# A change to a kernel

A Trainium2 kernel in raw Bass. Each change is traced through the code before it is run; then its result is given, and at the end why.

## The inputs

From the reference program:

~~~python
D_MODEL = 1024
BATCH = 1
SEQ = 256
DEPTH = 2
BLOCK = 128
EPS = 1e-6
NEG = -1e30
MLA_HEADS = 8
MLA_Q_RANK = 256
MLA_KV_RANK = 128
MLA_NOPE = 64
MLA_ROPE = 32
MLA_V = 64
MLA_WIDTH = MLA_HEADS * MLA_V
ROPE_THETA = 10000.0
SWA_HEADS = 8
SWA_KV_HEADS = 2
SWA_GROUP = SWA_HEADS // SWA_KV_HEADS
SWA_HEAD_DIM = 64
SWA_WINDOW = 128
SWA_WIDTH = SWA_HEADS * SWA_HEAD_DIM
SWA_KV_WIDTH = SWA_KV_HEADS * SWA_HEAD_DIM
DIFF_HEADS = 4
DIFF_HEAD_DIM = 64
DIFF_WIDTH = DIFF_HEADS * 2 * DIFF_HEAD_DIM
REL_BUCKETS = 32
REL_MAX_DIST = 128
REL_HEADS = SWA_HEADS + DIFF_HEADS
N_BRANCH = 3
IN_SPLITS = (MLA_Q_RANK, MLA_KV_RANK, MLA_ROPE, MLA_WIDTH,
             SWA_WIDTH, SWA_KV_WIDTH, SWA_KV_WIDTH, SWA_WIDTH,
             DIFF_WIDTH, DIFF_WIDTH, DIFF_WIDTH, DIFF_WIDTH,
             N_BRANCH * D_MODEL)
IN_COLS = sum(IN_SPLITS)
DEPTH_2 = 1
GRID_W = 64
CTX_LEN = 256
NA_HEAD_DIM = 64
N_NA_HEADS = (D_MODEL // 2) // NA_HEAD_DIM
NA_WIN_H = 8
NA_WIN_W = 16
def setup_inputs(seed=0):
    out = dict(first_inputs(seed))
    for name, value in second_inputs(seed + 1).items():
        if name != "x":
            out[name + "_2"] = value
    return out
def setup_inputs(seed=0):
    import zlib
    import numpy as np
    out = dict(_drawn_inputs(seed))
    spreads = {}
    factors = {'g_q': 2.696, 'sink': 8.0, 'g_post2_2': 4.34, 'na_rpb_2': 7.704}
    for name, (base, spread) in spreads.items():
        noise = np.random.default_rng([zlib.crc32(name.encode()), seed]).standard_normal(out[name].shape)
        drawn = base * np.exp(spread * noise) if base else spread * noise
        out[name] = jnp.asarray(drawn.astype(out[name].dtype))
    for name, factor in factors.items():
        out[name] = (out[name] * factor).astype(out[name].dtype)
    return out
~~~

## The kernel

This version passes the check below. Parts that the changes do not touch are left out, as marked.

~~~python
from contextlib import ExitStack
import math
import numpy as np
import concourse.bass as bass
from concourse import mybir
ALU = mybir.AluOpType
ACT = mybir.ActivationFunctionType
F32 = mybir.dt.float32
U32 = mybir.dt.uint32
AX_X = mybir.AxisListType.X
P = 128
D = 1024
S = 256
KT = D // P
TT = S // P
# ... lines 16 to 25 left out
QK = NOPE + ROPE
# ... lines 27 to 29 left out
RING = 6
MRING = 13
# ... lines 32 to 58 left out
def layer_jobs():
    jobs = []
# ... lines 61 to 95 left out
JOBS = layer_jobs()
NJOB = len(JOBS)
# ... lines 98 to 127 left out
WHOLE = (0, 1, 2, 3)
def share(jobs, first, last, parts, t):
# ... lines 130 to 135 left out
    mine = {}
# ... lines 137 to 147 left out
    kind, h, _ = UNITS[u]
# ... lines 149 to 169 left out
def shape_constants():
# ... lines 171 to 197 left out
        later[name] = np.concatenate([head, head]).astype(np.float32)
    i = np.arange(P)
    block = (i[:, None] // 32) == (i[None, :] // 32)
# ... lines 201 to 207 stand in the diff
    later["iota"] = np.broadcast_to(np.arange(S, dtype=np.float32), (P, S))
    spread = np.zeros((P, 16, 32), np.float32)
    for e in range(16):
# ... lines 211 to 214 left out
for _set in range(2):
# ... lines 216 to 219 left out
    NCONST.append(_o)
# ... lines 221 to 246 left out
class Signal:
    def __init__(self, sem, per=0, base=0):
        self.sem, self.per, self.base, self.l, self.n = sem, per, base, 0, 0
    def enter(self, l):
        self.l, self.n = l, 0
    def at(self, l, k):
        assert not isinstance(l, int) or l * self.per + k + self.base > 0, "a wait that has nothing to wait for"
        assert isinstance(l, int) or k + self.base > 0, "a wait that may be against zero"
        return l * self.per + k + self.base
    def up(self):
        self.n += 1
        return 1
    def last(self):
        return self.at(self.l, self.n)
NA_H, HG_H, CH = 8, 4, 32
# ... lines 262 to 265 left out
def second_loads():
    loads = []
    for name in ORDER2:
        for r in (0, 512):
            loads.append(("w_in_2", r, 4, IN2[name], 512))
        for m in MODS_AFTER.get(name, ()):
            for r in (0, 512):
                loads.append(("w_mods", r, 4, 512 * m, 512))
    for c in range(2):
        for r in (0, 512):
            loads.append(("w_out_2", r, 4, 512 * c, 512))
    return loads
LOADS2 = second_loads()
SCAN_MODS = ((("mod", 0), ("mod", 1)), (("modT2", 0), ("mod", 2), ("modT2", 1), ("mod", 3)),
             (("modT2", 2), ("mod", 4), ("modT2", 3), ("mod", 5)), (("modT2", 4), ("modT2", 5)))
def second_jobs():
    jobs = [("xT2", i, ()) for i in range(4)] + [("cT", i, ()) for i in range(4)]
    jobs += [("gate2", i, ()) for i in range(3)]
# ... lines 284 to 291 left out
    for n in range(2):
        jobs.append(("tq", n, i["qn"]))
    for n in range(2):
        jobs.append(("tk", n, i["kn"]))
    for n in range(2):
        jobs.append(("tkc", n, i["kn"]))
    jobs += [("rq", n, ()) for n in range(2)] + [("rk", n, ()) for n in range(2)]
    jobs += [("nv", n, i["vn"]) for n in range(4)]
    jobs += [("tqh", n, i["qh"]) for n in range(2)]
    for z in ("zf", "zb"):
        jobs += [(z, n, i[z]) for n in range(4)]
    jobs += [("gh", n, i["gh"]) for n in range(2)]
# ... lines 304 to 315 stand in the diff
        jobs += [("wo2", 2 * c + t, (out_load + 2 * c, out_load + 2 * c + 1)) for t in range(2)]
    jobs += [("xT3", i, ()) for i in range(4)]
    return jobs
JOBS2 = second_jobs()
JOB2 = {(j[0], j[1]): n for n, j in enumerate(JOBS2)}
LAST2 = {i: n for n, j in enumerate(JOBS2) for i in j[2]}
FILL2, AFTER_FILL2 = JOB2["tqh", 0], JOB2["ih", 0]
# ... lines 323 to 330 left out
def chunk_at(d, p):
    return p if d == 0 else (7 - p if p < 8 else 23 - p)
NE, CAP, FF = 16, 32, 2752
# ... lines 334 to 338 left out
def expert_loads():
    loads, used, n = [], [], 0
    for e in range(NE):
        for kt in range(8):
            n += kt < 7
            for kind in ("gate", "up"):
                loads.append((e, kind, kt))
# ... lines 346 to 353 left out
    for n, (_, kind, i) in enumerate(loads):
# ... lines 355 to 360 left out
def blocks_kernel(nc, A, out):
    scr_t5 = nc.dram_tensor("t5_rows", (12, 32, REL), F32, kind="Internal").ap()
    scr_na = nc.dram_tensor("na_rows", (120, 4096), F32, kind="Internal").ap()
    with ExitStack() as ctx:
        arena = ctx.enter_context(nc.sbuf_tensor("arena", [P, 53200], F32))
        psum = ctx.enter_context(nc.psum_tensor("banks", [P, 8, 512], F32))
        def sem(name):
            return ctx.enter_context(nc.semaphore(name))
        mark = [0]
        def take(n, at=None):
# ... lines 371 to 384 left out
        xn = take(TT * D)
# ... lines 386 to 402 left out
        e0 = mark[0]
# ... lines 404 to 419 left out
        def view(t, a, b):
            return t.rearrange("p (a b) -> p a b", a=a, b=b)
# ... lines 422 to 446 left out
        bank = [psum[:, i, :] for i in range(BANKS)]
        SB = [psum[:, 3, :], psum[:, 4, :]]
# ... lines 449 to 451 left out
        job_done = Signal(sem("product_done"), NJOB)
        bank_read = [Signal(sem(f"bank_read{i}"), NJOB // BANKS, 1 + PRE // BANKS) for i in range(BANKS)]
# ... lines 454 to 493 left out
        def leave(name):
            for s_ in by_engine[name]:
                if s_.per and s_ is not job_done:
                    assert s_.n == s_.per, (s_.sem.name if hasattr(s_.sem, "name") else s_, name, s_.n, s_.per)
        def made(l, j):
            return (l + 1) * NJOB + j + 1
        def reader(j):
            return bank_read[j % BANKS].sem
        def free(l, j):
            return bank_read[j % BANKS].at(l, j // BANKS)
        def taken(l, j):
            return bank_read[j % BANKS].at(l, j // BANKS + 1)
# ... lines 506 to 512 left out
        def _(sp):
# ... lines 514 to 516 left out
            for i in range(MOD_LOADS):
                if i >= RING:
                    sp.wait_ge(job_done.sem, made(0, FIRST_MODS.index(("ada", (i - RING) // 2)) - PRE))
                s_ = i % RING
                src = A["w_mods"][0, 512 * (i % 2):512 * (i % 2) + 512, 512 * (i // 2):512 * (i // 2) + 512]
                sp.dma_start(view(ring[:, s_, :], 4, 512), src.rearrange("(k p) c -> p k c", p=P)).then_inc(ring_full[s_], 16)
            with sp.Fori(0, LAYERS) as l:
                for i, (name, r, k, c0, w) in enumerate(LOADS):
# ... lines 525 to 528 left out
                    s_ = i % RING
                    sp.dma_start(view(ring[:, s_, 0:k * w], k, w), dram(name, l, r, k, c0, w)).then_inc(ring_full[s_], 16)
        @block.tensor
        def _(pe):
# ... lines 533 to 558 left out
            with pe.Fori(0, LAYERS) as l:
# ... lines 560 to 578 left out
                def job(j, quarters=WHOLE):
# ... lines 580 to 672 left out
                def scores(u):
                    if u >= 2:
                        pe.wait_ge(exp_done.sem, exp_done.at(l, u))
                    for t in range(2):
                        a = slice(t * P, t * P + P)
                        for i in range(2):
                            kind, h, c = UNITS[u + i]
                            r = slice(64 * i, 64 * i + 64)
                            if kind == "swa":
                                q_, k_ = qbv[r, h // 2, a], kbv[r, (h // 4) ^ i, :]
                            elif kind == "diff":
                                q_, k_ = qcv[r, h, a], kcv[r, h, :]
                            else:
                                q_, k_ = qav[0:QK, h, a], kav[0:QK, h, :]
# ... lines 687 to 923 left out
        def _(dve):
# ... lines 925 to 945 left out
            with dve.Fori(0, LAYERS) as l:
# ... lines 947 to 979 left out
                nc.vector.tensor_tensor(lam[:, 4:5], lam[:, 3:4], lam[:, 2:3], ALU.subtract).then_inc(v_own.sem, v_own.up())
                dve.wait_ge(v_own.sem, v_own.last())
                nc.vector.tensor_scalar(lam[:, 4:5], lam[:, 4:5], L("laminit", 0, 1), None, ALU.subtract).then_inc(v_own.sem, v_own.up())
# ... lines 983 to 992 left out
                dve.wait_ge(job_done.sem, made(l, j))
# ... lines 994 to 996 left out
                R = slice(NOPE, QK)
                cos, sin = C("cos32")[R], C("sin32")[R]
                j = JOB_OF["rotk", 0]
                dve.wait_ge(job_done.sem, made(l, j))
# ... lines 1001 to 1004 left out
                nc.vector.tensor_tensor(kav[R, :, :], th[R, 0:S].unsqueeze(1).to_broadcast([ROPE, 8, S]),
                                        th[R, 512:512 + S].unsqueeze(1).to_broadcast([ROPE, 8, S]), ALU.add).then_inc(reader(j), 1)
                dve.wait_ge(reader(j), taken(l, j))
                for kind, n, _ in MIDDLE:
# ... lines 1009 to 1011 left out
                    dve.wait_ge(job_done.sem, made(l, j))
# ... lines 1013 to 1016 left out
                    q_ = qav[R, 2 * n:2 * n + 2, :]
# ... lines 1018 to 1020 left out
                    nc.vector.tensor_tensor(q_, q_, two(cos), ALU.mult).then_inc(v_own.sem, v_own.up())
                    dve.wait_ge(v_own.sem, v_own.last())
                    nc.vector.tensor_tensor(q_, q_, tmp, ALU.add).then_inc(reader(j), 1)
                    dve.wait_ge(reader(j), taken(l, j))
# ... lines 1025 to 1080 left out
                for t in range(TICKS):
# ... lines 1082 to 1094 left out
                    for j in fill_jobs(t):
                        kind, n, _ = JOBS[j]
                        if kind == "modT":
                            dve.wait_ge(job_done.sem, made(l, j))
# ... lines 1099 to 1104 left out
                    if t - 1 in TURN:
                        m, full = tile_of(t - 1)
                        if full:
                            dve.wait_ge(reader(JOB_OF["z", m // 2]), taken(l, JOB_OF["z", m // 2]))
# ... lines 1109 to 1118 left out
                for n in range(12):
                    j = JOB_OF["wo", n]
                    br, i2 = divmod(n, 4)
                    dve.wait_ge(job_done.sem, made(l, j))
                    if n == 0:
                        for i in range(12):
                            dve.wait_ge(reader(JOB_OF["g", i]), taken(l, JOB_OF["g", i]))
# ... lines 1126 to 1129 left out
                    else:
                        nc.vector.scalar_tensor_tensor(th[:, 0:512], gsl, 1.0, bank[j % BANKS], ALU.add, ALU.mult).then_inc(v_own.sem, v_own.up())
                        dve.wait_ge(v_own.sem, v_own.last())
                        dve.wait_ge(reader(JOB_OF["wo", n - 4]), taken(l, JOB_OF["wo", n - 4]))
                        nc.vector.tensor_tensor(hT[:, a], hT[:, a], th[:, 0:512], ALU.add).then_inc(reader(j), 1)
                        dve.wait_ge(reader(j), taken(l, j))
                for n in range(4):
                    j = JOB_OF["wout", n]
                    c, t = divmod(n, 2)
                    dve.wait_ge(job_done.sem, made(l, j))
# ... lines 1140 to 1154 left out
        def at(a, n):
            return arena[:, a:a + n]
# ... lines 1157 to 1162 left out
        GH = qcT
# ... lines 1164 to 1170 left out
        vna = take2(2048)
        nab = take2(4096)
        EZ = take2(4096)
        qh = take2(1024)
        assert m2[0] <= b2 + 14848 - 162
# ... lines 1176 to 1189 stand in the diff
        hcTv, cxv, mixv = view(hcT, 8, S), view(cx, 2, D), view(mix, 8, S)
        hT3v = view(hT3, 8, S)
        vnav, Vnv, GHv = view(vna, 4, 512), view(Vn, 4, 512), view(GH, 2, 512)
        nabv = nab.rearrange("p (t h k) -> p t h k", t=2, h=8)
# ... lines 1194 to 1202 stand in the diff
        sm2 = take(160, at=b2 + 14848 - 162)
        ss4 = s4
        AB1 = [sm2[:, 64:80], sm2[:, 80:96]]
        AB2 = sm2[:, 96:112]
# ... lines 1207 to 1209 left out
        dec = small[:, 8:136].rearrange("p (d h c) -> p d h c", d=2, h=4)
        own2, oa2 = Signal(sem("vector_step_2")), Signal(sem("scalar_step_2"))
        cx_in, row_in, cst2_in, nab_in = sem("context_in"), sem("gate_rows_in"), sem("tables_2_in"), sem("window_bias_in")
        row3_in, wr_in = sem("gate_rows_3_in"), sem("router_weights_in")
        sq2, ms2, rs2 = Signal(sem("squares_2")), Signal(sem("mean_square_2")), Signal(sem("inverse_root_2"))
        xn2 = Signal(sem("normalised_2"))
        cols2 = Signal(sem("modulation_columns_2"))
        lbx = Signal(sem("bound_exps"))
        lbs = Signal(sem("bound_shifted"))
        s2, mx2, ex2, pn2 = (Signal(sem(n)) for n in ("scores_2", "maximum_2", "exp_2", "probs_2"))
# ... lines 1220 to 1228 stand in the diff
        def bank2(j):
            return bank[j % BANKS]
        @block.sync
        def _(sp):
            for i, (name, r, k, c0, w) in enumerate(LOADS2):
                if i < RING:
                    sp.wait_ge(job_done.sem, L2 * NJOB + LAST_USER[i - RING + NLOAD] + 1)
                else:
                    sp.wait_ge(job_done.sem, (L2 + 1) * NJOB + LAST2[i - RING] + 1)
                s_ = i % RING
                src = A[name][LAYERS + 1 if name == "w_mods" else 0, r:r + k * P, c0:c0 + w].rearrange("(k p) c -> p k c", p=P)
                sp.dma_start(view(ring[:, s_, 0:k * w], k, w), src).then_inc(ring_full[s_], 16)
        @block.tensor
        def _(pe):
# ... lines 1243 to 1249 left out
            def job(j, quarters=WHOLE):
                kind, n, loads = JOBS2[j]
                b = bank2(j)
                if 0 in quarters:
                    pe.wait_ge(reader(j), free(L2, j))
# ... lines 1255 to 1259 left out
                elif kind == "modT2":
                    pe.wait_ge(reader(JOB2["mod", n]), taken(L2, JOB2["mod", n]))
# ... lines 1262 to 1264 left out
                elif kind in ("gate2", "gate3"):
                    if kind == "gate3" and n == 0:
                        pe.wait_ge(reader(JOB2["modT2", 5]), taken(L2, JOB2["modT2", 5]))
# ... lines 1268 to 1277 left out
                elif kind in ("tq", "tk", "tkc", "tqh") or (kind in ("zf", "zb")):
                    ctx_ = kind == "tkc" or (kind in ("zf", "zb") and n < 2)
                    if kind == "tq" and n == 0:
                        for jj in range(JOB2["xT2", 3] - 2, JOB2["xT2", 3] + 1):
                            pe.wait_ge(reader(jj), taken(L2, jj))
                    rhs = hcTv if ctx_ else hTv
                    for q_ in quarters:
                        i = q_ // 2
                        for kt in range(4 * (q_ % 2), 4 * (q_ % 2) + 4):
# ... lines 1287 to 1289 left out
                elif kind in ("rq", "rk"):
                    src = qT2 if kind == "rq" else rawk
                    pe.wait_ge(reader(JOB2["tq" if kind == "rq" else "tk", n]), taken(L2, JOB2["tq" if kind == "rq" else "tk", n]))
                    mm = pe.matmul(b, C("rot128"), src[:, 512 * n:512 * n + 512], start=True, stop=True)
                elif kind in ("nv", "ih", "gh"):
# ... lines 1295 to 1298 left out
                elif kind == "A":
                    d, t = divmod(n, 2)
                    pe.wait_ge(qk2.sem, qk2.at(0, d + 1))
                    for h in range(4):
                        a = slice(t * P, t * P + P)
                        mm = pe.matmul(b[:, h * P:h * P + P], KDv[d][:, h, a], QDv[d][:, h, a], start=True, stop=True)
                elif kind == "kkT":
                    h, d = divmod(n, 2)
                    if n == 0:
# ... lines 1308 to 1322 stand in the diff
                        for t in range(2):
                            mm = pe.transpose(b[:, i * S + t * P:i * S + t * P + P],
                                              HGv[:, t, (2 * n + i) * P:(2 * n + i) * P + P], ident)
                elif kind == "wo2":
                    c, t = divmod(n, 2)
                    if n == 0:
                        pe.wait_ge(reader(JOB2["oT", 0]), taken(L2, JOB2["oT", 0]))
                        pe.wait_ge(reader(JOB2["oT", 1]), taken(L2, JOB2["oT", 1]))
# ... lines 1331 to 1337 left out
            for j in range(FILL2):
                job(j)
            for j in range(FILL2 - BANKS, FILL2):
                pe.wait_ge(reader(j), taken(L2, j))
            for t in range(TICKS2):
                if t < UNITS2 and t % 2 == 0:
                    if t >= 2:
                        pe.wait_ge(mx2.sem, mx2.at(0, t))
                    for c, (q_, k_) in enumerate(((qR2v, kr2v), (qT2v, kc2v))):
                        for i in range(2):
                            h, q = unit2(t + i)
                            r = slice(64 * i, 64 * i + 64)
                            mm = pe.matmul(SB[i][:, S * c:S * c + S], q_[r, h // 2, q * P:q * P + P], k_[r, h // 2, :],
# ... lines 1351 to 1361 left out
                for j, quarters in fill2_shares(t):
                    job(j, quarters)
                if t >= 1 and t % 2 == 0:
# ... lines 1365 to 1368 left out
                    for k in range(4):
                        for i in range(2):
                            u = t - 2 + i
                            h, q = unit2(u)
                            mm = pe.matmul(OBv[64 * i:64 * i + 64, m % 2, q * P:q * P + P], vnav[:, (k + 2) % 4, h * 64:h * 64 + 64],
# ... lines 1374 to 1379 stand in the diff
            for k in range(4):
                pe.wait_ge(reader(JOB2["ih", k]), taken(L2, JOB2["ih", k]))
            for k in range(4):
                pe.wait_ge(reader(JOB2["A", k]), taken(L2, JOB2["A", k]))
            for d in range(2):
                for t in range(2):
                    for h in range(4):
# ... lines 1387 to 1409 stand in the diff
                job(j)
        @block.scalar
        def _(act):
            act.wait_ge(x_done.sem, x_done.at(LAYERS, 0))
            act.dma_start(cxv, A["ctx_2"][0].rearrange("(t p) d -> p t d", p=P)).then_inc(cx_in, 16)
            act.dma_start(G1, A["g_post1_2"].to_broadcast([P, D])).then_inc(row_in, 16)
            act.dma_start(E[:, 0:D], A["b_mod_2"][:, 2 * D:3 * D].to_broadcast([P, D])).then_inc(row_in, 16)
            act.dma_start(cst2, A["consts2"]).then_inc(cst2_in, 16)
# ... lines 1418 to 1424 left out
            def out_job(j, outp, inp, func=ACT.Copy, **kw):
                act.wait_ge(job_done.sem, made(L2, j))
                nc.scalar.activation(outp, inp, func, **kw).then_inc(reader(j), 1)
            def modulated(kind, i, dst, ab):
                j = JOB2[kind, i]
                b = bank2(j)
                act.wait_ge(job_done.sem, made(L2, j))
# ... lines 1432 to 1441 left out
            nc.scalar.activation(lb[:, 0:8], lb[:, 0:8], ACT.Exp).then_inc(lbx.sem, lbx.up())
# ... lines 1443 to 1451 left out
            for t in range(TICKS2):
                if t < UNITS2:
                    act.wait_ge(mx2.sem, mx2.at(0, t + 1))
                    nc.scalar.activation(Ev[:, t % 3, :], Ev[:, t % 3, :], ACT.Exp, bias=nm2[:, t % 3:t % 3 + 1],
                                         accum_out=dn2[:, t % 3:t % 3 + 1]).then_inc(ex2.sem, ex2.up())
                if t >= 1:
# ... lines 1458 to 1461 left out
                    nc.scalar.copy(pTv[:, u % 2, :], TB).then_inc(pt2.sem, pt2.up())
                for j in fill2(t):
                    kind, n, _ = JOBS2[j]
                    b = bank2(j)
                    if kind == "tqh":
                        out_job(j, qh[:, 512 * n:512 * n + 512], b)
                    elif kind in ("zf", "zb"):
                        dst = EZv[:, int(kind == "zb"), 2 * (n % 2):2 * (n % 2) + 2, S * (n // 2):S * (n // 2) + S]
                        act.wait_ge(job_done.sem, made(L2, j))
                        nc.scalar.activation(dst, view(b, 2, S), ACT.Exp, scale=-1.0).then_inc(reader(j), 1)
# ... lines 1472 to 1476 left out
            def values_job(n):
                out_job(JOB2["ih", n], Vnv[:, n, :], bank2(JOB2["ih", n]))
            values_job(0)
            for d in range(2):
                act.wait_ge(bx2.sem, bx2.at(0, d + 1))
# ... lines 1482 to 1502 stand in the diff
            act.wait_ge(job_done.sem, made(L2, JOB2["modT2", 5]))
            act.dma_start(G2, A["g_post2_2"].to_broadcast([P, D])).then_inc(row3_in, 16)
            act.wait_ge(in2.sem, in2.at(0, 8))
            act.dma_start(wr, A["w_router_2"][0].rearrange("(k p) e -> p k e", p=P)).then_inc(wr_in, 16)
            for t in range(2):
                nc.scalar.activation(th[:, 512 * t:512 * t + 512], OT[t], ACT.Square).then_inc(sq2.sem, sq2.up())
            for n in range(2):
                j = JOB2["oT", n]
                out_job(j, mix[:, 1024 + 512 * n:1024 + 512 * n + 512], bank2(j))
            for n in range(4):
                j = JOB2["wo2", n]
                c, t = divmod(n, 2)
                act.wait_ge(reader(j), taken(L2, j))
# ... lines 1516 to 1528 left out
        def _(pool):
# ... lines 1530 to 1534 left out
            pool.wait_ge(cx_in, 16)
            for t in range(2):
                for rq in range(2):
                    for h in range(NA_H):
# ... lines 1539 to 1556 stand in the diff
            nc.gpsimd.tensor_tensor(rsn[:, 4:8], msn[:, 4:8], half[:, 0:4], ALU.pow).then_inc(rs2.sem, rs2.up())
            for k in (5, 6):
                pool.wait_ge(ms2.sem, ms2.at(0, k))
                nc.gpsimd.tensor_tensor(rsn[:, 0:2], msn[:, 0:2], half[:, 0:2], ALU.pow).then_inc(rs2.sem, rs2.up())
        @block.vector
        def _(dve):
# ... lines 1563 to 1565 left out
            nc.vector.tensor_tensor(lb[:, 0:4], l0, lb[:, 16:20], ALU.subtract)
            nc.vector.tensor_tensor(lb[:, 4:8], l1, lb[:, 16:20], ALU.subtract).then_inc(lbs.sem, lbs.up())
# ... lines 1568 to 1572 left out
            for k in range(BANKS):
                dve.wait_ge(reader(k), free(L2, k))
# ... lines 1575 to 1586 left out
            for kind, dst, ab in (("xT2", hTv, AB1[0]), ("cT", hcTv, AB1[1])):
                for i in (1, 3):
                    j = JOB2[kind, i]
                    b = bank2(j)
                    dve.wait_ge(job_done.sem, made(L2, j))
# ... lines 1592 to 1597 left out
            def spread_gate(kind, g_, r_):
                for n in range(3):
                    j = JOB2[kind, n]
                    a = slice(3 * P * n, min(D, 3 * P * n + 3 * P))
                    dve.wait_ge(job_done.sem, made(L2, j))
                    nc.vector.tensor_tensor(r_[:, a], bank2(j)[:, 0:a.stop - a.start], r_[:, a], ALU.add).then_inc(own2.sem, own2.up())
# ... lines 1604 to 1615 left out
            for n in range(2):
                j = JOB2["tkc", n]
                dve.wait_ge(job_done.sem, made(L2, j))
                nc.vector.tensor_copy(kc2[:, 512 * n:512 * n + 512], bank2(j)).then_inc(reader(j), 1)
            two = lambda a: a.unsqueeze(1).to_broadcast([P, 2, S])
            for kind in ("rq", "rk"):
                for n in range(2):
                    j = JOB2[kind, n]
                    dve.wait_ge(job_done.sem, made(L2, j))
                    tmp = view(th[:, 0:512], 2, S)
                    nc.vector.tensor_tensor(tmp, view(bank2(j), 2, S), two(C("sinna")), ALU.mult).then_inc(own2.sem, own2.up())
                    dve.wait_ge(own2.sem, own2.last())
                    if kind == "rq":
                        q_ = qR2v[:, 2 * n:2 * n + 2, :]
                        nc.vector.tensor_tensor(q_, qT2v[:, 2 * n:2 * n + 2, :], two(C("cosna")), ALU.mult).then_inc(own2.sem, own2.up())
                        dve.wait_ge(own2.sem, own2.last())
                        nc.vector.tensor_tensor(q_, q_, tmp, ALU.add).then_inc(reader(j), 1)
# ... lines 1633 to 1637 left out
                    dve.wait_ge(reader(j), taken(L2, j))
            dve.wait_ge(nab_in, 16 * 32)
            for t in range(TICKS2):
                if t < UNITS2:
# ... lines 1642 to 1647 left out
                    nc.vector.tensor_scalar(Ev[:, i, S:2 * S], SB[t % 2][:, S:2 * S], 0.125, None, ALU.mult).then_inc(own2.sem, own2.up())
# ... lines 1649 to 1658 left out
                for j in fill2(t):
                    kind, n, _ = JOBS2[j]
                    if kind in ("zf", "zb"):
                        dve.wait_ge(reader(j), taken(L2, j))
# ... lines 1663 to 1673 left out
                    elif kind == "gh":
                        dve.wait_ge(reader(j), taken(L2, j))
                        nc.vector.scalar_tensor_tensor(view(GHv[:, n, :], 4, P), view(GHv[:, n, :], 4, P), 1.0,
                                                       V("hgn").unsqueeze(1).to_broadcast([P, 4, P]), ALU.add, ALU.mult).then_inc(own2.sem, own2.up())
                if t >= 1 and (t - 1) % 4 == 3:
                    dve.wait_ge(pv2.sem, pv2.at(0, t))
                    nc.vector.tensor_copy(mixv[:, m, :], OBv[:, m % 2, :]).then_inc(or2.sem, or2.up())
# ... lines 1681 to 1692 stand in the diff
                                                       ALU.mult, ALU.add)
# ... lines 1694 to 1704 stand in the diff
                nc.vector.tensor_tensor(KDv[d], KDv[d], view(Kb2[d], 4, 512)[:, :, S:], ALU.mult)
                nc.vector.tensor_tensor(KK[d], KK[d], Kb2[d], ALU.mult).then_inc(qk2.sem, qk2.up())
            for k in range(4):
                j = JOB2["A", k]
                dve.wait_ge(job_done.sem, made(L2, j))
# ... lines 1710 to 1742 stand in the diff
                        dve.wait_ge(job_done.sem, made(L2, j))
                        nc.vector.tensor_reduce(mcv[:, 4 * n:4 * n + 4, :], partial_rows(bank2(j)), AX_X,
                                                ALU.add).then_inc(reader(j), 1)
# ... lines 1746 to 1750 left out
            for t in range(2):
# ... lines 1752 to 1754 left out
                for h in range(4):
                    a = slice(h * P, h * P + P)
# ... lines 1757 to 1759 left out
            for n in (4, 5):
                dve.wait_ge(reader(JOB2["modT2", n]), taken(L2, JOB2["modT2", n]))
# ... lines 1762 to 1765 left out
            dve.wait_ge(row3_in, 32)
            spread_gate("gate3", G2, xn[:, 0:D])
            for n in range(4):
                j = JOB2["wo2", n]
                c, t = divmod(n, 2)
                dve.wait_ge(job_done.sem, made(L2, j))
                nc.vector.tensor_copy(xnv[:, t, 512 * c:512 * c + 512], bank2(j)).then_inc(reader(j), 1)
# ... lines 1773 to 1788 left out
            for i in (1, 3):
                j = JOB2["xT3", i]
                b = bank2(j)
                dve.wait_ge(job_done.sem, made(L2, j))
# ... lines 1793 to 1830 left out
        def _(sp):
            for n, (e, kind, i) in enumerate(MLOADS):
                if n == 0:
                    sp.wait_ge(in2.sem, in2.at(0, 2 * HG_H))
                elif n == 6:
                    sp.wait_ge(job_done.sem, made(L2, JOB2["oT", 1]))
                elif n == 7:
                    sp.wait_ge(job_done.sem, made(L2, JOB2["wo2", 3]))
# ... lines 1839 to 1844 left out
                s_ = n % MRING
                if kind == "down":
                    w_ = A["w_down_2"][0, e]
                    if i < 10:
                        hf, i2 = divmod(i, 5)
                        r0 = hf * HALF + 2 * P * i2
                        sp.dma_start(mslot[s_][:, 0:2 * D], w_[r0:r0 + 2 * P, :].rearrange("(p k) c -> p (k c)", k=2)).then_inc(moe_full[s_], 16)
                    else:
                        sp.dma_start(mslot[s_][:, 0:D], w_[LAST:HALF, :]).then_inc(moe_full[s_], 16)
                        sp.dma_start(mslot[s_][:, D:D + 512],
                                     w_[FF - 64:FF, :].rearrange("r (h c) -> (r h) c", h=2)).then_inc(moe_full[s_], 16)
                else:
                    src = A["w_gate_2" if kind == "gate" else "w_up_2"][0, e, P * i:P * i + P, :]
                    sp.dma_start(mslot[s_], src).then_inc(moe_full[s_], 16)
# ... lines 1859 to 1863 left out
        def _(pe):
            pe.wait_ge(wr_in, 16)
            for i in range(4):
                pe.wait_ge(reader(JOB2["xT3", i]), taken(L2, JOB2["xT3", i]))
# ... lines 1868 to 1876 left out
            pe.matmul(MB, ones[0:NE, :], SPR[0:NE, 0, :], start=True, stop=True).then_inc(routed.sem, routed.up())
# ... lines 1878 to 1915 left out
            for e in range(NE):
# ... lines 1917 to 1945 left out
                for pr in range(5):
                    tiles = []
# ... lines 1948 to 2124 left out
~~~

## The check

Each version is built for the chip and then run in the instruction-level simulator with its race detector on. The run must end, and the outputs must be finite and agree with the reference within bounds. A version can fail by a data race, a semaphore race, a deadlock, NaN or inf, wrong values, a read of memory that it has not written, or a refusal by the build. The simulator fills memory that was never written with NaN and refuses most reads of bytes that still belong to an earlier tile.

## Change 1, to the kernel above

~~~diff
--- before.py
+++ after.py
@@ -201,7 +201,8 @@
     later["low"] = (block & (i[:, None] <= i[None, :])).astype(np.float32)
     later["high"] = (block & (i[:, None] >= i[None, :])).astype(np.float32)
     reset = np.ones((P, 512), np.float32)
-    reset[:, ::32] = 0.0
+    reset[:, 0] = 0.0
+    reset[:, S::32] = 0.0
     later["reset"] = reset
     later["turn"] = np.stack([1 - i % 2, i % 2], 1).astype(np.float32)
     later["tok"] = np.stack([i, i + P], 1).astype(np.float32)
@@ -304,12 +305,12 @@
     jobs += [("ih", n, i["ih"]) for n in range(4)]
     for d in range(2):
         jobs += [("A", 2 * d + t, ()) for t in range(2)]
+    jobs += [("kkT", d, ()) for d in range(2)]
     for h in range(HG_H):
-        for d in range(2):
-            jobs.append(("kkT", 2 * h + d, ()))
-        for s in range(4):
-            for d in range(2):
-                jobs.append(("kv", 8 * h + 2 * s + d, ()))
+        jobs.append(("kvc", h, ()))
+        jobs += [("kv", 2 * h + d, ()) for d in range(2)]
+        if h + 1 < HG_H:
+            jobs += [("kkT", 2 * (h + 1) + d, ()) for d in range(2)]
         jobs += [(k, n, i[n] if k == "mod" else ()) for k, n in SCAN_MODS[h]]
     jobs += [("oT", n, ()) for n in range(2)] + [("gate3", i, ()) for i in range(3)]
     for c in range(2):
@@ -1176,14 +1177,12 @@
         KK = [at(q0, 2048), at(q0 + 2048, 2048)]
         QD = [at(q0 + 4096, 1024), at(q0 + 5120, 1024)]
         KC = at(q0 + 6144, 4096)
-        Vbd = [KC[:, 0:2048], KC[:, 2048:4096]]
         Kb2, CS2 = [vna, xn], [nab[:, 2048:4096], at(e0, 2048)]
         KD = [nab[:, 0:1024], nab[:, 1024:2048]]
-        SX = [nab[:, 2048:3072], nab[:, 3072:4096]]
+        SX = [nab[:, 2048:4096], at(e0, 2048)]
         hT3 = mix
-        KTb = vna[:, 0:1024]
-        wr = view(KTb[:, 0:8 * NE], 8, NE)
-        ST = vna[:, 1024:1536]
+        KTb = [vna[:, 0:1024], vna[:, 1024:2048]]
+        wr = view(vna[:, 0:8 * NE], 8, NE)
         AT = EZ[:, 0:2048]
         HG = EZ[:, 2048:3072]
         qT2v, qR2v, kr2v, kc2v = view(qT2, 4, S), view(qR2, 4, S), view(kr2, 4, S), view(kc2, 4, S)
@@ -1194,9 +1193,7 @@
         EZv = EZ.rearrange("p (d h t) -> p d h t", d=2, h=4)
         qhv = view(qh, 4, S)
         KKv, QDv, KDv = [view(a, 4, 512) for a in KK], [view(a, 4, S) for a in QD], [view(a, 4, S) for a in KD]
-        Vbdv = [a.rearrange("p (t c v) -> p t c v", t=4, c=4) for a in Vbd]
-        SXv = [view(a, 8, P) for a in SX]
-        STv = ST.rearrange("p (d i v) -> p d i v", d=2, i=2)
+        SXv = [a.rearrange("p (d i v) -> p d i v", d=2, i=8) for a in SX]
         HGv = view(HG, 2, 512)
         rawk = E[:, 0:1024]
         OT = [TB, OB]
@@ -1220,9 +1217,8 @@
         t2, pt2, pv2, or2 = (Signal(sem(n)) for n in ("transposed_2", "copied_2", "values_2", "output_copied_2"))
         lf2, cs2, bx2, dx2, qk2 = (Signal(sem(n)) for n in ("forget_keys", "forget_logs", "decay_logs", "decay_exps",
                                                               "decayed"))
-        vb0 = Signal(sem("block_values"))
-        vz = Signal(sem("block_values_zeroed"))
         in2 = Signal(sem("states_used"))
+        kv_done, kv_read = Signal(sem("first_tile_products")), Signal(sem("first_tile_states"))
         hg2 = Signal(sem("readout_ready"))
         xd2 = Signal(sem("x_updated_2"))
         L2 = LAYERS
@@ -1308,15 +1304,12 @@
                         pe.wait_ge(qk2.sem, qk2.at(0, 2))
                     for i in range(4):
                         mm = pe.transpose(b[:, i * P:i * P + P], KKv[d][:, h, i * P:i * P + P], ident)
-                elif kind == "kv":
-                    h, r = divmod(n, 8)
-                    s_, d = divmod(r, 2)
-                    tt = s_ if d == 0 else (1, 0, 3, 2)[s_]
-                    if s_ == 0:
-                        pe.wait_ge(reader(JOB2["kkT", 2 * h + d]), taken(L2, JOB2["kkT", 2 * h + d]))
-                        pe.wait_ge(vb0.sem, vb0.at(0, h + 1))
-                    mm = pe.matmul(b, KTb[:, 512 * d + tt * P:512 * d + tt * P + P],
-                                   Vbdv[h % 2][:, tt, :, :].rearrange("p c v -> p (c v)"), start=True, stop=True)
+                elif kind == "kvc":
+                    for d in range(2):
+                        pe.wait_ge(reader(JOB2["kkT", 2 * n + d]), taken(L2, JOB2["kkT", 2 * n + d]))
+                        for tt in range(2):
+                            mm = pe.matmul(b[:, d * P:d * P + P], KTb[n % 2][:, 512 * d + tt * P:512 * d + tt * P + P],
+                                           Vnv[:, tt, n * P:n * P + P], start=tt == 0, stop=tt == 1)
                 elif kind == "oT":
                     pe.wait_ge(hg2.sem, hg2.at(0, 2))
                     for i in range(2):
@@ -1374,6 +1367,25 @@
                                            pTv[:, u % 2, k * P:k * P + P], start=k == 0, stop=k == 3)
                             if k == 3:
                                 mm.then_inc(pv2.sem, pv2.up())
+            def chunk_products(h, outs, tiles, last):
+                for c in range(4):
+                    for d in range(2):
+                        r = (c + 2 * d) % 4
+                        mm = pe.matmul(outs[d][:, r * P:r * P + P],
+                                       KTb[h % 2][32 * r:32 * r + 32, 512 * d + tiles[d] * P:512 * d + tiles[d] * P + P],
+                                       Vnv[32 * r:32 * r + 32, tiles[d], h * P:h * P + P], start=True, stop=True)
+                        if c == 3:
+                            mm.then_inc(last.sem, last.up())
+            def first_tiles(h):
+                if h >= 1:
+                    for d in range(2):
+                        pe.wait_ge(kv_read.sem, kv_read.at(0, 2 * (h - 1) + d + 1))
+                chunk_products(h, SB, (2, 3), kv_done)
+            def last_tiles(h):
+                js = [JOB2["kv", 2 * h + d] for d in range(2)]
+                for j in js:
+                    pe.wait_ge(reader(j), free(L2, j))
+                chunk_products(h, [bank2(j) for j in js], (3, 2), job_done)
             for j in range(AFTER_FILL2, JOB2["kkT", 0]):
                 job(j)
             pe.wait_ge(or2.sem, or2.at(0, 4))
@@ -1387,23 +1399,27 @@
                         mm = pe.matmul(OT[t][:, h * P:h * P + P], AT[:, (2 * d + t) * 512 + h * P:(2 * d + t) * 512 + h * P + P],
                                        Vnv[:, 2 + t, h * P:h * P + P], start=d == 0 and h == 0, stop=False,
                                        skip_group_check=True)
+            for d in range(2):
+                job(JOB2["kkT", d])
             for h in range(HG_H + 1):
                 if h < HG_H:
-                    for j in range(JOB2["kkT", 2 * h], JOB2["kv", 8 * h + 1] + 1):
-                        job(j)
+                    job(JOB2["kvc", h])
+                    first_tiles(h)
+                    last_tiles(h)
                 if h >= 1:
                     for d in range(2):
-                        j = JOB2["kv", 8 * (h - 1) + 6 + d]
+                        j = JOB2["kv", 2 * (h - 1) + d]
                         pe.wait_ge(reader(j), taken(L2, j))
-                        for p in range(8):
-                            c = chunk_at(d, p + 8) - 8
+                        for i in range(8):
+                            c = chunk_at(d, i + 8) - 8
                             t, c4 = divmod(c, 4)
                             mm = pe.matmul(OT[t][32 * c4:32 * c4 + 32, (h - 1) * P:h * P], QDv[d][:, h - 1, c * CH:c * CH + CH],
-                                           SXv[d][:, p, :], start=False, stop=h == HG_H and d == 1, skip_group_check=True)
+                                           SXv[(h - 1) % 2][:, d, i, :], start=False, stop=h == HG_H and d == 1, skip_group_check=True)
                         mm.then_inc(in2.sem, in2.up())
                 if h < HG_H:
-                    for j in range(JOB2["kv", 8 * h + 2], JOB2["kv", 8 * h + 7] + 1):
-                        job(j)
+                    if h + 1 < HG_H:
+                        for d in range(2):
+                            job(JOB2["kkT", 2 * (h + 1) + d])
                     for kind, n in SCAN_MODS[h]:
                         job(JOB2[kind, n])
             for j in range(JOB2["oT", 0], len(JOBS2)):
@@ -1482,21 +1498,28 @@
                 cum = view(CS2[0], 4, 512) if d == 0 else EZv[:, 1]
                 nc.scalar.activation(QDv[d], cum[:, :, S:], ACT.Exp)
                 nc.scalar.activation(KDv[d], cum[:, :, S:], ACT.Exp, scale=-1.0)
-                nc.scalar.activation(dec[:, d], CS2[d].rearrange("p (h c i) -> p h c i", h=4, i=CH)[:, :, :, CH - 1], ACT.Exp)
+                nc.scalar.activation(dec[:, d, :, 0:8], CS2[d].rearrange("p (h c i) -> p h c i", h=4, i=CH)[:, :, 8:16, CH - 1], ACT.Exp)
                 nc.scalar.activation(KK[d], KK[d], ACT.Exp).then_inc(dx2.sem, dx2.up())
                 for n in ((1, 2), (3,))[d]:
                     values_job(n)
-            for w in range(8):
-                h, d = divmod(w, 2)
-                j = JOB2["kkT", w]
-                act.wait_ge(job_done.sem, made(L2, j))
+            for h in range(HG_H + 1):
                 if h >= 1:
-                    act.wait_ge(job_done.sem, made(L2, JOB2["kv", 8 * (h - 1) + 6 + d]))
-                nc.scalar.copy(KTb[:, 512 * d:512 * d + 512], bank2(j)).then_inc(reader(j), 1)
-                if w == 0:
-                    act.dma_start(xn[:, 0:D], A["b_mod_2"][:, 5 * D:6 * D].to_broadcast([P, D])).then_inc(row3_in, 16)
-                if d == 1:
-                    for kind, n in SCAN_MODS[h]:
+                    j = JOB2["kvc", h - 1]
+                    act.wait_ge(job_done.sem, made(L2, j))
+                    if h >= 3:
+                        act.wait_ge(in2.sem, in2.at(0, 2 * (h - 3) + 2))
+                    nc.scalar.copy(SXv[(h - 1) % 2][:, :, 0, :], view(bank2(j)[:, 0:S], 2, P)).then_inc(reader(j), 1)
+                if h < HG_H:
+                    for d in range(2):
+                        j = JOB2["kkT", 2 * h + d]
+                        act.wait_ge(job_done.sem, made(L2, j))
+                        if h >= 2:
+                            act.wait_ge(job_done.sem, made(L2, JOB2["kv", 2 * (h - 2) + 1]))
+                        nc.scalar.copy(KTb[h % 2][:, 512 * d:512 * d + 512], bank2(j)).then_inc(reader(j), 1)
+                    if h == 0:
+                        act.dma_start(xn[:, 0:D], A["b_mod_2"][:, 5 * D:6 * D].to_broadcast([P, D])).then_inc(row3_in, 16)
+                if h >= 1:
+                    for kind, n in SCAN_MODS[h - 1]:
                         if kind == "mod":
                             j = JOB2[kind, n]
                             out_job(j, mrow2[:, 512 * (n % 2):512 * (n % 2) + 512], bank2(j))
@@ -1539,18 +1562,6 @@
                         src = bass.AP(tensor=scr_na.tensor, offset=(h * 15 + 7 - 2 * t - rq) * 4096,
                                       ap=[[64, 64], [4096, 4], [1, 64]])
                         pool.dma_start(nabv[64 * rq:64 * rq + 64, t, h, :].rearrange("p (a b) -> p a b", a=4), src).then_inc(nab_in, 16)
-            pool.wait_ge(job_done.sem, made(L2, JOB2["ih", 3]))
-            nc.gpsimd.memset(KC, 0.0).then_inc(vz.sem, vz.up())
-            pool.wait_ge(vz.sem, vz.last())
-            for n in range(4):
-                pool.wait_ge(reader(JOB2["ih", n]), taken(L2, JOB2["ih", n]))
-            for h in range(HG_H):
-                if h >= 2:
-                    pool.wait_ge(job_done.sem, (L2 + 1) * NJOB + JOB2["kv", 8 * (h - 2) + 7] + 1)
-                for c in range(4):
-                    r = slice(32 * c, 32 * c + 32)
-                    ins = nc.gpsimd.tensor_copy(Vbdv[h % 2][r, :, c, :], Vnv[r, :, h * P:h * P + P])
-                ins.then_inc(vb0.sem, vb0.up())
             pool.wait_ge(ms2.sem, ms2.at(0, 3))
             nc.gpsimd.tensor_tensor(rsn[:, 0:4], msn[:, 0:4], half[:, 0:4], ALU.pow).then_inc(rs2.sem, rs2.up())
             pool.wait_ge(ms2.sem, ms2.at(0, 4))
@@ -1681,12 +1692,14 @@
             dve.wait_ge(own2.sem, own2.last())
             dve.wait_ge(pv2.sem, pv2.at(0, UNITS2))
             dve.wait_ge(or2.sem, or2.last())
-            chunks = lambda a: a.rearrange("p (c i) -> p c i", i=CH)
             for d in range(2):
                 nc.vector.tensor_scalar(Kb2[d], EZ[:, 2048 * d:2048 * d + 2048], -1.0, 1.0, ALU.mult, ALU.add).then_inc(lf2.sem, lf2.up())
             for d in range(2):
+                heads = lambda a: view(a, 4, 512)
+                mine = lambda a: heads(a)[:, :, S:].rearrange("p h (c i) -> p h c i", i=CH)
+                others = lambda a: heads(a)[:, :, 0:S]
                 EZd = EZ[:, 2048 * d:2048 * d + 2048]
-                ends = chunks(CS2[d])[:, :, CH - 1:CH].to_broadcast([P, 64, CH])
+                ends = mine(CS2[d])[:, :, :, CH - 1:CH].to_broadcast([P, 4, 8, CH])
                 dve.wait_ge(cs2.sem, cs2.at(0, d + 1))
                 for h in range(4):
                     ins = nc.vector.tensor_tensor_scan(view(CS2[d], 4, 512)[:, h, :], C("reset"), EZv[:, d, h, :], 0.0,
@@ -1694,11 +1707,13 @@
                 ins.then_inc(own2.sem, own2.up())
                 dve.wait_ge(own2.sem, own2.last())
                 if d == 0:
-                    nc.vector.tensor_tensor(chunks(KK[0]), ends, chunks(CS2[0]), ALU.subtract).then_inc(bx2.sem, bx2.up())
+                    nc.vector.tensor_tensor(others(KK[0]), others(CS2[0])[:, :, S - 1:S].to_broadcast([P, 4, S]),
+                                            others(CS2[0]), ALU.subtract)
+                    nc.vector.tensor_tensor(mine(KK[0]), ends, mine(CS2[0]), ALU.subtract).then_inc(bx2.sem, bx2.up())
                 else:
                     nc.vector.tensor_tensor(KK[1], CS2[1], EZd, ALU.subtract).then_inc(own2.sem, own2.up())
                     dve.wait_ge(own2.sem, own2.last())
-                    nc.vector.tensor_tensor(chunks(EZd), ends, chunks(KK[1]), ALU.subtract).then_inc(bx2.sem, bx2.up())
+                    nc.vector.tensor_tensor(mine(EZd), ends, mine(KK[1]), ALU.subtract).then_inc(bx2.sem, bx2.up())
             for d in range(2):
                 dve.wait_ge(dx2.sem, dx2.at(0, d + 1))
                 nc.vector.tensor_tensor(QDv[d], QDv[d], qhv, ALU.mult)
@@ -1710,33 +1725,35 @@
                 mask = C("low" if k < 2 else "high").unsqueeze(1).to_broadcast([P, 4, P])
                 nc.vector.tensor_tensor(view(AT[:, 512 * k:512 * k + 512], 4, P), view(bank2(j), 4, P), mask, ALU.mult).then_inc(reader(j), 1)
             for h in range(HG_H):
-                for s_ in range(4):
-                    js = [JOB2["kv", 8 * h + 2 * s_ + d] for d in range(2)]
-                    for j in js:
-                        dve.wait_ge(job_done.sem, made(L2, j))
-                    last = 3 if s_ < 3 else 2
+                S_ = SXv[h % 2]
+                for s_ in range(2):
+                    js = [JOB2["kv", 2 * h + d] for d in range(2)]
+                    for d in range(2):
+                        if s_ == 0:
+                            dve.wait_ge(kv_done.sem, kv_done.at(0, 2 * h + d + 1))
+                        else:
+                            dve.wait_ge(job_done.sem, made(L2, js[d]))
+                    if s_ == 0:
+                        dve.wait_ge(reader(JOB2["kvc", h]), taken(L2, JOB2["kvc", h]))
+                    last = 3 if s_ == 0 else 2
                     for cc in range(last + 1):
                         for d in range(2):
-                            p = 4 * s_ + cc
+                            i = 4 * s_ + cc
                             c = cc if d == 0 else 3 - cc
-                            kv = bank2(js[d])[:, c * P:c * P + P]
+                            kv = (SB[d] if s_ == 0 else bank2(js[d]))[:, c * P:c * P + P]
                             if cc == 0 and s_ > 0:
-                                dve.wait_ge(reader(js[d] - 2), taken(L2, js[d] - 2))
+                                dve.wait_ge(kv_read.sem, kv_read.at(0, 2 * h + d + 1))
                             elif cc > 0:
                                 dve.wait_ge(own2.sem, own2.at(0, own2.n - (0 if cc == last and d == 1 else 1)))
-                            place = lambda q_: STv[:, d, q_ % 2, :] if q_ < 7 else SXv[d][:, q_ - 7, :]
-                            if p == 7 and h >= 1:
-                                dve.wait_ge(in2.sem, in2.at(0, 2 * (h - 1) + d + 1))
-                            if p == 0:
-                                ins = nc.vector.tensor_copy(place(0), kv)
+                            ins = nc.vector.scalar_tensor_tensor(S_[:, d, i + 1, :], S_[:, d, i, :],
+                                                                 dec[:, d, h, chunk_at(d, i + 8) - 8:chunk_at(d, i + 8) - 7],
+                                                                 kv, ALU.mult, ALU.add)
+                            if cc < last:
+                                ins.then_inc(own2.sem, own2.up())
+                            elif s_ == 0:
+                                ins.then_inc(kv_read.sem, kv_read.up())
                             else:
-                                ins = nc.vector.scalar_tensor_tensor(place(p), place(p - 1),
-                                                                     dec[:, d, h, chunk_at(d, p):chunk_at(d, p) + 1],
-                                                                     kv, ALU.mult, ALU.add)
-                            if cc == last:
                                 ins.then_inc(reader(js[d]), 1)
-                            else:
-                                ins.then_inc(own2.sem, own2.up())
                 for kind, n in SCAN_MODS[h]:
                     if kind == "modT2":
                         j = JOB2[kind, n]
~~~

### Trace

1. The hunks in order.
   - `reset` keeps zeros at column 0 and at 256, 288, ..., 480.
   - The job list gets `kvc` (one per head) and two `kv` per head. `kkT` moves one head ahead.
   - `Vbd` and `ST` go. `SX` becomes two 2048-float buffers, on `nab[2048:4096]` and at `e0`. `KTb` becomes two halves of `vna`.
   - `vb0` and `vz` go; `kv_done` and `kv_read` arrive.
   - PE gets the `kvc` job, `chunk_products`, `first_tiles` (banks `SB`), `last_tiles` and a new head loop.
   - ACT writes `dec[..., 0:8]`, `KTb[h % 2]` and state slot 0.
   - Pool loses the memset and block copies.
   - DVE changes the decay exponents and the state recurrence.

2. Reset and exponents. With no reset inside 0..255, direction 0 writes `others(CS2[0])[255] - others(CS2[0])[i]`, the decay from token i to the end of the context. Direction 1 keeps `CS2[1] - EZd`, an exclusive sum over tokens 0..i-1. That is the backward decay, since `chunk_at(1,p)` runs 7..0 over the context. The two subtractions for `KK[0]` cover columns 0..255 and 256..511. `EZd` is rewritten only in `mine`, and ACT reads only `cum[:, :, S:]`. These values match the old recurrence collapsed into one sum.

3. `dec`. The view is [P,4,16,32]; `[:, :, 8:16, 31]` gives [P,4,8] for the target slice. DVE indexes `chunk_at(d, i+8) - 8` for i = 0..6: 0..6 forward and 7..1 backward. All were written.

4. Recurrence. For s_=0, i = 0..3 uses forward tile 2 with c = 0..3, and backward tile 3 with c = 3..0. For s_=1, i = 4..6 uses tiles 3 and 2. Slot i+1 is slot i times decay plus product. Readout uses slots 0..7, where slot 0 comes from `kvc` and slot 7 from i=6. No slot is unwritten.

5. Job order. The list for head 0 is kkT0, kkT1, kvc0, kv0, kv1, kkT2, kkT3, mod0, mod1, then kvc1. PE issues exactly that. `chunk_products` at c=3 increments once for d=0 and once for d=1, so `made(L2, kv0)` and `made(L2, kv1)` are met by their own products. Head 3 ends with kv7 and modT2 4, 5. Counts agree.

6. Could job banks deadlock? `BANKS` is not printed; three fits `SB` being banks 3 and 4. Then kkT2 needs kvc0 read, which is ACT's first action at h=1. kkT3 needs kv0 and mod0 needs kv1, both read by DVE. DVE waits for kvc0, which ACT copies without waiting for kkT2. At h=2, kkT4 is copied after kv1, already issued. kvc2 is copied after `in2` reaches 2, which PE posts at h=1. kvc3 needs 4, posted at h=2. modT2 0 needs mod0, copied by ACT at h=1. No cycle appears.

7. `own2` waits. Let N be the count after cc=0. At cc=1, d=0 waits N-1 and d=1, after one more increment, waits N. At cc=last, d=0 waits n-1 and d=1 waits n because d=0 posted none. At s_=1, cc=0, `kv_read.at(0, 2h+d+1)` is the increment of that direction's slot 4. Each read of the previous state is ordered.

8. `SB` reuse. For h=0 the old readers are the attention scores; PE has waited for `or2` at 4, after DVE's attention work. For h=1 PE waits for `kv_read` 1 and 2; for h=3, values 5 and 6. DVE reads only after both `kv_done` counts, so PE and DVE are never together in these banks.

9. `KTb` and `SX` reuse. `KTb[0]` is rewritten for head 2 after kv1, the last head-0 product in PE order. `SX[0]` slot 0 for head 2 follows `in2` 2; DVE's slots 1..7 follow the kvc2 read increment, so they inherit it. `CS2` readers finished before `qk2`, and kvc0 comes after `qk2`. The `xn` DMA now follows kkT1, hence `qk2` 2. `wr` in `vna` still follows `in2` 8.

10. Is anything else live at `e0` during the scan? `SX[1]` now lives there until the last readout. The addresses of `mrow2` and `G2` are left out. `G2` is loaded after modT2 5, which can precede head 3's readout, so an overlap would matter. The printed lines show none; this remains open.

11. Pool removal. The zeroing and copies served only `Vbd`, which no printed line reads now. PE has already waited for all four `ih` reads before using `Vnv`.

12. PSUM flags. In `kvc`, the d=0 group closes at tt=1 before d=1 starts in other columns. Each chunk product is one complete `start=True, stop=True` write of disjoint columns; clearing bits leaves data intact, so nothing accumulated is lost.

13. Row tiles. Products use 32-partition operands at 0, 32, 64, 96, which are legal starts. The order is r0 to bank d0, r2 to bank d1, r1 to bank d0, r3 to bank d1. Could r0 and r1 overlap in the same bank? Columns differ, yet the Trainium skill's PSUM page says different row tiles must not write one bank at the same time and that this raises a collision. Its TensorE page says such tiles run concurrently, and in-order completion does not separate them. The alternation keeps only immediate neighbours in separate banks. No wait separates r0 from r1. On silicon this is a hazard; whether the simulator's detector treats disjoint columns from one in-order queue as a conflict is not settled by the code.

14. Weighing. Arithmetic, counts, buffer reuse and job order close. The riskiest access is the row-tile pair into one bank; bytes are disjoint, PE issues them in order, and DVE reads after the final increment. That line closes data ordering but not the silicon bank rule. Second is the unseen layout at `e0`. The forecast is a pass, with a PSUM conflict as the leading alternative.

Verdict before the run: it passes the check (chance of passing: 66 in 100).

### Result

The version failed with a data race.

~~~text
PsumBankConflict: PSUM bank conflict (core 0): PE WRITE(banks) and the earlier PE WRITE(banks) both use PSUM bank 3, partitions 0-31, and nothing orders them: the earlier instruction is PE instruction #2480 and engine PE is only synchronized with PE instructions through #2475. PSUM collision: two Tensor Engine matmuls from different row tiles (stationary operands at SBUF partitions 0 and 32, tiling mode 32x128) write the same PSUM bank quadrant (partitions 0-127 and 0-127) without ordering. The PE array runs different row tiles of one tiling mode concurrently; on trn2 this is NRT error 1004 (PSUM_COLLISION) at 4 or more fp32 columns per matmul and silently wrong sums at 1-2 columns.
Prior Instruction I-4497 :  PE Matmult out=[dt.float32@banks_set+1536:[[4096, 128], [1, 128]]] in=[dt.float32@arena_set+23552:[[53200, 32], [1, 128]], dt.float32@arena_set+35359:[[53200, 32], [1, 128]]] start_tensor_calc=True stop_tensor_calc=True tile_size=(32, 128) tile_position=(0, 0) 
Current Instruction I-4499 :  PE Matmult out=[dt.float32@banks_set+1664:[[4096, 128], [1, 128]]] in=[dt.float32@arena_set+1725952:[[53200, 32], [1, 128]], dt.float32@arena_set+1737759:[[53200, 32], [1, 128]]] start_tensor_calc=True stop_tensor_calc=True tile_size=(32, 128) tile_position=(32, 0) 
~~~

## Trying a fix

Step 13 found this: in `chunk_products`, PE instruction #2480 (row tile 0) and I-4499 (row tile 32) both write bank 3, columns 0 and 128, with synchronization only through #2475. This repair orders successive `c` rounds, in `first_tiles` and `last_tiles` alike, by matmul completion.

~~~diff
--- before.py
+++ after.py
@@ -1220,4 +1220,5 @@
         in2 = Signal(sem("states_used"))
         kv_done, kv_read = Signal(sem("first_tile_products")), Signal(sem("first_tile_states"))
+        kv_row = Signal(sem("row_tile_products"))
         hg2 = Signal(sem("readout_ready"))
         xd2 = Signal(sem("x_updated_2"))
@@ -1370,4 +1371,6 @@
             def chunk_products(h, outs, tiles, last):
                 for c in range(4):
+                    if c > 0:
+                        pe.wait_ge(kv_row.sem, kv_row.last())
                     for d in range(2):
                         r = (c + 2 * d) % 4
@@ -1377,4 +1380,6 @@
                         if c == 3:
                             mm.then_inc(last.sem, last.up())
+                        elif d == 1:
+                            mm.then_inc(kv_row.sem, kv_row.up())
             def first_tiles(h):
                 if h >= 1:
~~~

Each round writes one row tile per bank, and the next round waits for the round's second product, whose completion covers the first because matmuls complete in order. The first round is already ordered by `kv_read` or the bank readers. `kv_row` gets three increments per call, each waited for. The `job_done` counts stay. Risks are one more semaphore and the unprinted layout at `e0`, which the first failure could have hidden; a pass is likelier. Chance of passing: 77 in 100.

The patched version passed the check.

The run confirms that waits between rounds clear the conflict; the patched version was not run on a chip. The patch cures the fault. It gives up overlap between rounds, even of products in different banks. The forecast's "The first round is already ordered by `kv_read` or the bank readers" is false for `first_tiles(0)`: `kv_read` is awaited under `if h >= 1`, and the wait on `or2` orders head 0.

## Why change 1 failed

The rule is the PSUM page's of the Trainium skill: TensorE writes from different row tiles of one tiling mode must not meet unordered in one bank × quadrant. Before the change, each `kv` job was one matmul with all 128 rows of `KTb` against block-spread values in `Vbdv`, so a single row tile wrote the bank. A chip would be harmed: the page gives a collision error at 4 or more fp32 columns per matmul, and these have 128.

The trace in hindsight. Step 13 reached the exact pair, r0 and r1 into the d = 0 bank, and correctly found that "No wait separates r0 from r1". It rightly named a hazard on silicon, but called the question whether the simulator's detector flags it "not settled by the code", and step 14 forecast a pass.

What was assumed is that disjoint columns and one in-order queue might satisfy the check. The rule goes by bank × quadrant, not by address, so disjoint columns do not help; and the PE array runs different row tiles of one tiling mode concurrently, so one in-order queue does not help either.

Step 14 also says the fact that PE issues in order "closes data ordering". That is true for DVE's reads after the final increment, and step 14 itself excepts "the silicon bank rule". The fault lies in that exception, and the forecast gave it too little weight. Completion in order keeps row tiles of one tiling mode apart only where a wait on that completion or an explicit drain stands between them; the patched version adds such a wait.

Step 12 cleared the same writes by looking only at the accumulation bits. The question left open in step 10, about buffers at `e0`, played no part in this failure; `SX` keeps that address in the patched version, which passes. The counts in steps 5 to 8 hold when recounted.

To carry over. When matmuls take their stationary operands from different row tiles, such as the 32-partition slices here, check that no two from different row tiles of one tiling mode write the same PSUM bank quadrant without a wait or an explicit drain that orders them. Disjoint columns and issue order on the TensorE queue do not make it safe.
